# A change to a kernel

A Trainium2 kernel in Tile for eight cores. Each change is traced through the code before it is run; then its result is given, and at the end why.

## The inputs

From the reference program:

~~~python
D_MODEL = 2048
BATCH = 1
SEQ = 1024
DEPTH = 1
ATT_HEAD_DIM = D_MODEL // 16
ATT_HEADS = 8
ATT_KV_HEADS = 2
ATT_WIDTH = ATT_HEADS * ATT_HEAD_DIM
ATT_KV_WIDTH = ATT_KV_HEADS * ATT_HEAD_DIM
WINDOW = 128
ATT_BLOCK = 128
ROPE_THETA = 10000.0
M_HEADS = 4
M_V_DIM = D_MODEL // 8
M_QK_DIM = M_V_DIM // 2
M_WIDTH = M_HEADS * M_V_DIM
M_QK_WIDTH = M_HEADS * M_QK_DIM
M_CHUNK = 64
MIX_WIDTH = ATT_WIDTH + M_WIDTH
IN_SIZES = (ATT_WIDTH, ATT_KV_WIDTH, ATT_KV_WIDTH, M_QK_WIDTH, M_QK_WIDTH, M_WIDTH, M_WIDTH, 4 * M_HEADS)
IN_WIDTH = ATT_WIDTH + 2 * ATT_KV_WIDTH + 2 * M_QK_WIDTH + 2 * M_WIDTH + 4 * M_HEADS
N_EXPERTS = 16
EXPERT_FF = D_MODEL // 2
CAPACITY_FACTOR = 2
EPS = 1e-6
kernel_name = "hymba_style_swa_mlstm_ec_moe_encoder"
_drawn_inputs = setup_float32
def setup_float32(seed: int = 0) -> dict:
    key = jax.random.key(0)
    ks = jax.random.split(key, 16)
    f32 = jnp.float32
    nrm = lambda k, shape, scale: jax.random.normal(k, shape, f32) * scale
    f_bias = jnp.linspace(3.0, 6.0, M_HEADS, dtype=f32)
    gate_noise = nrm(ks[5], (DEPTH, 4, M_HEADS), 0.1)
    b_gates = gate_noise + jnp.stack([jnp.zeros((M_HEADS,), f32), jnp.zeros((M_HEADS,), f32), f_bias, f_bias])[None]
    return {
        "x": nrm(ks[0], (BATCH, SEQ, D_MODEL), 1.0),
        "c": nrm(ks[1], (BATCH, D_MODEL), 1.0),
        "w_ada": nrm(ks[2], (DEPTH, D_MODEL, 6 * D_MODEL), 0.5 * D_MODEL ** -0.5),
        "b_ada": nrm(ks[3], (DEPTH, 6 * D_MODEL), 0.01),
        "w_in": nrm(ks[4], (DEPTH, D_MODEL, IN_WIDTH), D_MODEL ** -0.5),
        "b_gates": b_gates,
        "q_gain": 1.0 + nrm(ks[6], (DEPTH, ATT_HEAD_DIM), 0.1),
        "k_gain": 1.0 + nrm(ks[7], (DEPTH, ATT_HEAD_DIM), 0.1),
        "sink": nrm(ks[8], (DEPTH, ATT_HEADS), 1.0),
        "m_gain": 1.0 + nrm(ks[9], (DEPTH, M_WIDTH), 0.1),
        "w_out": nrm(ks[10], (DEPTH, MIX_WIDTH, D_MODEL), MIX_WIDTH ** -0.5),
        "w_router": nrm(ks[11], (DEPTH, D_MODEL, N_EXPERTS), D_MODEL ** -0.5),
        "w_gate": nrm(ks[12], (DEPTH, N_EXPERTS, D_MODEL, EXPERT_FF), D_MODEL ** -0.5),
        "w_up": nrm(ks[13], (DEPTH, N_EXPERTS, D_MODEL, EXPERT_FF), D_MODEL ** -0.5),
        "w_down": nrm(ks[14], (DEPTH, N_EXPERTS, EXPERT_FF, D_MODEL), EXPERT_FF ** -0.5),
    }
def setup_float32(seed=0):
    import zlib
    import numpy as np
    out = dict(_drawn_inputs(seed))
    spreads = {}
    factors = {'b_ada': 5.603, 'q_gain': 8.0, 'k_gain': 8.0, 'sink': 8.0, 'm_gain': 4.556}
    for name, (base, spread) in spreads.items():
        noise = np.random.default_rng([zlib.crc32(name.encode()), seed]).standard_normal(out[name].shape)
        drawn = base * np.exp(spread * noise) if base else spread * noise
        out[name] = __import__('jax').numpy.asarray(drawn.astype(out[name].dtype))
    for name, factor in factors.items():
        out[name] = (out[name] * factor).astype(out[name].dtype)
    return out
def setup_inputs():
    return {k: jnp.asarray(v).astype(jnp.bfloat16) for k, v in setup_float32(0).items()}
~~~

## The kernel

This version passes the check below. Parts that the changes do not touch are left out, as marked.

~~~python
import numpy as np
import ml_dtypes
import concourse.bass as bass
from concourse import mybir
from concourse.libnrt import (
    TRN2_NUM_CORES_PER_NODE, PhysicalAddress, get_dma_mask_from_physical, logical_to_physical_core_id,
)
from concourse.kernels.custom_comms.mesh import tile_mesh_einops_device
F32 = mybir.dt.float32
BF = mybir.dt.bfloat16
AF = mybir.ActivationFunctionType
OP = mybir.AluOpType
AX = mybir.AxisListType
ALL = ("core_a", "core_b", "hbm")
GROUPS = [list(range(8))]
EPS = 1e-6
QS = 128.0 ** -0.5
NEG = -1.0e30
def input_shard_spec():
    return {
        "x": (None, ALL, None),
        "w_gate": (None, ALL, None, None),
        "w_up": (None, ALL, None, None),
        "w_down": (None, ALL, None, None),
    }
# ... lines 26 to 46 left out
def kernel(tc, ins, outs):
    nc = tc.nc
    V, S, G, PE, SP = nc.vector, nc.scalar, nc.gpsimd, nc.tensor, nc.sync
# ... lines 50 to 59 left out
    def coll(out, in_, pat, kind, stream):
        tile_mesh_einops_device(tc, out, in_, replica_groups=GROUPS, stream=stream, **{kind: pat})
# ... lines 62 to 93 left out
    h2all_d = nc.dram_tensor("h2all", [1024, 2048], BF)
    modsend_d = nc.dram_tensor("modsend", [1024], BF)
    modall_d = nc.dram_tensor("modall", [8 * 1024], BF)
# ... lines 97 to 99 left out
    ):
        KB = 1024
        def bt(shape, dt, off, name):
            return big.tile(shape, dt, offset=off, name=name)
        idb = cp.tile([128, 2, 128], BF, name="idb")
        ident, onesb = idb[:, 0, :], idb[:, 1, :]
        cf = cp.tile([128, 5, 128], F32, name="cf")
        iota = cp.tile([128, 1], F32, name="iota")
        mhalf = cp.tile([128, 4], F32, name="mhalf")
        V.memset(mhalf[:], -0.5)
        one1 = cp.tile([1, 1], F32, name="one1")
        V.memset(one1[:], 1.0)
        modT = cp.tile([128, 8, 4], F32, name="modT")
# ... lines 113 to 117 left out
        payp = tc.sbuf_pool(name="payp", bufs=1, side="right")
        paypool = payp.__enter__()
        payload = paypool.tile([128, 8, 258], BF, name="payload", tag="payload")
        cbc = tc.sbuf_pool(name="cb", bufs=1, side="right")
        cbp = cbc.__enter__()
        cg = cbp.tile([128, 8, 128], BF, name="cg")
        sg = cbp.tile([128, 8, 128], BF, name="sg")
        sink = cp.tile([128, 1], F32, name="sink")
        wr = cp.tile([128, 16, 16], BF, name="wr")
        ca32 = cp.tile([128, 16], F32, name="ca32")
        wgt = cbp.tile([128, 16, 16], BF, name="wgt")
        ca = cp.tile([128, 16], BF, name="ca")
        ppc = tc.psum_pool(name="pbp", bufs=1)
        pp = ppc.__enter__()
        def ps_mm():
            return pp.tile([128, 512], F32, tag="mm", name="mm", bufs=2)
        def ps_tr():
            return pp.tile([128, 1024], BF, tag="tr", name="tr", bufs=1)
        def ps_st(dt=F32):
            return pp.tile([128, 1024 if dt == F32 else 2048], dt, tag="st", name="st", bufs=1)
        def ps_pv():
            return pp.tile([128, 512], F32, tag="pv", name="pv", bufs=2)
        def after(dma, ev):
            tc.add_manual_dep(dma.ins, ev.ins.name,
                              mybir.DependencyInfo(mybir.DependencyClass.Sync, mybir.DependencyReason.DATA),
                              reason="prefetch pacing")
        def rstd(out, ssum, n):
            G.tensor_scalar(out, ssum, 1.0 / n, EPS, OP.mult, OP.add)
            G.tensor_tensor(out, out, mhalf[:, 0:out.shape[-1]], OP.pow)
        def ada(t, ps, h0=0, nh=2):
            for k in range(16):
                PE.matmul(ps, lhsT=ca[:, k:k + 1], rhs=t[:, k, h0:h0 + nh].rearrange("p c n -> p (c n)"),
                          start=(k == 0), stop=(k == 15))
# ... lines 151 to 157 left out
        bg = cbp.tile([128, 16], BF, name="bg")
        xo = cbp.tile([128, 16, 128], BF, name="xo")
        gsb = cbp.tile([128, 8, 16], F32, name="gsb")
        qks = cbp.tile([128, 1024], BF, name="qks")
        mqk = cbp.tile([128, 2, 1024], BF, name="mqk")
        rope1 = cbp.tile([128, 2, 64], F32, name="rope1")
        gk = cbp.tile([128, 128], BF, name="gk")
        mask = cbp.tile([128, 3, 128], F32, name="mask")
        sinkb = cp.tile([128, 1], BF, name="sinkb")
        mgain = cbp.tile([128, 128], BF, name="mgain")
        bav = b_ada.rearrange("o (c n) -> o c n", c=6)
        onec = onesb[0:1, 0:1]
        with tc.sbuf_pool(name="pa", bufs=1) as pa:
            x_sb = pa.tile([128, 2048], BF, name="x_sb")
            SP.dma_start(out=x_sb[:], in_=x_d[0])
            c_sb = pa.tile([128, 16], BF, name="c_sb")
# ... lines 174 to 177 left out
            ba = pa.tile([1, 2, 256], BF, name="ba")
            SP.dma_start(out=ba[:], in_=bav[:, 0:2, bass.ds(pid * 256, 256)])
            e1 = pa.tile([128, 16], F32, name="e1")
# ... lines 181 to 185 left out
            sq = pa.tile([128, 2048], BF, name="sq")
            ss = pa.tile([128, 1], F32, name="ss")
            S.activation(sq[:], x_sb[:], AF.Square, accum_out=ss[:])
            rr = pa.tile([128, 1], F32, name="rr")
            rstd(rr[:], ss[:], 2048)
            xn = pa.tile([128, 2048], BF, name="xn")
            for h in range(2):
                V.tensor_scalar_mul(xn[:, h * 1024:(h + 1) * 1024], x_sb[:, h * 1024:(h + 1) * 1024], rr[:])
            xsend = pa.tile([128, 16, 128], BF, name="xsend")
            mps = ps_pv()
            def ada_col(j):
                for k in range(16):
                    PE.matmul(mps[:, j:j + 1], lhsT=adat[0][:, k, j // 2, (j % 2) * 128:(j % 2 + 1) * 128], rhs=ca[:, k:k + 1],
                              start=(k == 0), stop=False)
                PE.matmul(mps[:, j:j + 1], lhsT=ba[0:1, j // 2, (j % 2) * 128:(j % 2 + 1) * 128], rhs=onec, start=False, stop=True)
            def spin(n, src):
                w = ps_mm()
                for _ in range(n):
                    PE.matmul(w[:, 0:256], lhsT=ident, rhs=src, start=True, stop=True)
# ... lines 205 to 211 left out
            msend = pa.tile([128, 4], F32, name="msend")
# ... lines 213 to 220 left out
            def mod(k):
                return modT[:, k // 2, 2 + k % 2:3 + k % 2], modT[:, k // 2, k % 2:k % 2 + 1]
# ... lines 223 to 227 left out
            rope = pa.tile([128, 2, 8, 64], F32, name="rope")
            gq = pa.tile([128, 128], BF, name="gq")
            def mod_x(ks):
                for k in ks:
                    sc_, sh_ = mod(k)
                    if k % 8 in (2, 5):
                        S.activation(xT[:, :, k, :], xT[:, :, k, :], AF.Identity, bias=sh_, scale=sc_)
                    else:
                        V.tensor_scalar(xT[:, :, k, :], xT[:, :, k, :], sc_, sh_, OP.mult, OP.add)
# ... lines 237 to 240 left out
            gown = pa.tile([128, 16], F32, name="gown")
# ... lines 242 to 257 left out
            def gate_chain():
                V.tensor_tensor(gsb[:], gsb[:], bg[:].rearrange("p (o f) -> p o f", o=1).to_broadcast([128, 8, 16]), OP.add)
                gt = cbp.tile([128, 4, 8], F32, name="gt")
# ... lines 261 to 263 left out
                ab = cbp.tile([128, 16], F32, name="ab")
# ... lines 265 to 267 left out
                lf = cbp.tile([128, 16], F32, name="lf")
                V.scalar_tensor_tensor(lf[:], fz, 0.0, ab[:], OP.min, OP.subtract)
                pre = cbp.tile([128, 16], F32, name="pre")
                V.memset(pre[:], 0.0)
                zer = cbp.tile([128, 8], F32, name="zer")
# ... lines 273 to 281 left out
                Fs = cbp.tile([128, 2, 8], F32, name="Fs")
                V.tensor_copy(Fs[:], Fp[:, 0:16].rearrange("p (d b) -> p d b", d=2))
                A = cbp.tile([128, 64], F32, name="A")
# ... lines 285 to 290 left out
                AT = cbp.tile([64, 128], F32, name="AT")
                V.tensor_copy(AT[:], atp[0:64, 0:128])
                R1 = cbp.tile([64, 128], F32, name="R1")
# ... lines 294 to 296 left out
                bm = cbp.tile([64, 1], F32, name="bm")
# ... lines 298 to 302 left out
                bmr = cbp.tile([1, 64], F32, name="bmr")
                V.tensor_copy(bmr[:], bmp[0:1, 0:64])
                px = cbp.tile([1, 64], F32, name="px")
# ... lines 306 to 311 left out
                pxc = cbp.tile([64, 1], F32, name="pxc")
                V.tensor_copy(pxc[:], pxp[0:64, 0:1])
                MR = cbp.tile([64, 128], F32, name="MR")
                V.tensor_scalar_max(MR[:], R1[:], pxc[:])
                yield
                NB = bt([128, 2, 8, 128], F32, 0, "NB")
# ... lines 318 to 328 left out
                thr = cbp.tile([128, 2, 8], F32, name="thr")
# ... lines 330 to 346 left out
            kvs = cbp.tile([128, 4, 128], BF, name="kvs")
            mv = cbp.tile([128, 8, 132], BF, name="mv")
# ... lines 349 to 351 left out
            def kv_mm():
                kvq["ps"] = pp.tile([128, 512], F32, tag="gv", name="kvp", bufs=1)
                for k in range(16):
                    PE.matmul(kvq["ps"][:], lhsT=xo[:, k, :], rhs=wkv[:, k, :], start=(k == 0), stop=(k == 15))
                    if k in (5, 11):
                        next(chain)
                ck = pa.tile([128, 2, 128], F32, name="ck")
                for h in range(2):
                    V.tensor_tensor(ck[:, 0, h * 64:(h + 1) * 64], rope1[:, 0], gk[:, h * 64:(h + 1) * 64], OP.mult)
                V.scalar_tensor_tensor(ck[:, 1, 0:64], rope1[:, 1], -1.0, gk[:, 64:128], OP.mult, OP.mult)
                V.tensor_tensor(ck[:, 1, 64:128], rope1[:, 1], gk[:, 0:64], OP.mult)
                kvq["ck"] = ck
            def kv_post():
                kvp, ck = kvq["ps"], kvq["ck"]
                ss2 = pa.tile([128, 2], F32, name="ss2k")
                kr = pa.tile([128, 2, 128], F32, name="kr")
                ktok = pa.tile([128, 2, 128], BF, name="ktok")
# ... lines 369 to 379 left out
            def kv_tail():
                tr = ps_tr()
                for z in range(2):
                    PE.transpose(tr[:, z * 128:(z + 1) * 128], kvq["ktok"][:, z, :], ident)
                V.tensor_copy(kvs[:, 0:2, :], tr[:, 0:256].rearrange("p (z t) -> p z t", z=2))
                coll(kvr[:], kvs[:], "R p z f -> S p R z f", "repeat", "kv")
# ... lines 386 to 395 left out
            gf = pa.tile([128, 2, 128], F32, name="gf")
# ... lines 397 to 400 left out
                gv = gf[:, 0, h * 64:(h + 1) * 64].rearrange("p (o f) -> p o f", o=1).to_broadcast([128, 8, 64])
                gw = gf[:, 1, (1 - h) * 64:(2 - h) * 64].rearrange("p (o f) -> p o f", o=1).to_broadcast([128, 8, 64])
                V.tensor_tensor(cg[:, :, h * 64:(h + 1) * 64], rope[:, 0], gv, OP.mult)
                V.tensor_tensor(sg[:, :, h * 64:(h + 1) * 64], rope[:, 1], gw, OP.mult)
        def pass2(b, ps, k0, k1):
            for k in range(k0, k1):
                ev = PE.matmul(ps[:, 0:384], lhsT=xT[:, b, k, :], rhs=wl[:, k, 128:512], start=(k == 0), stop=(k == 15))
            return ev
        wov = w_out.rearrange("(k p) n -> p k n", p=128)
        wg_v = [ins["w_gate"][0, e].rearrange("(k p) f -> p k f", p=128) for e in range(2)]
        wu_v = [ins["w_up"][0, e].rearrange("(k p) f -> p k f", p=128) for e in range(2)]
        wd_v = [ins["w_down"][0, e].rearrange("(k p) f -> p k f", p=128) for e in range(2)]
        def load_w(view, off, name, nk, nf, evs=()):
            if off is None:
                t = s4p.tile([128, nk, nf], BF, name=name, tag=name)
            else:
                t = bt([128, nk, nf], BF, off, name)
            for q in range(4):
                d = SP.dma_start(out=t[:, q * nk // 4:(q + 1) * nk // 4, :], in_=view[:, q * nk // 4:(q + 1) * nk // 4, :])
                if q < len(evs):
                    after(d, evs[q])
            return t
        with (
            tc.sbuf_pool(name="pb", bufs=1) as pb,
            tc.sbuf_pool(name="pb2", bufs=2) as pb2,
        ):
            adat.append(bt([128, 16, 2, 256], BF, O3 + 16 * KB, "ada1"))
            adat.append(bt([128, 16, 2, 256], BF, 48 * KB, "ada2"))
            kvl = pb.tile([128, 8, 2, 128], BF, name="kvl")
            W = pb.tile([128, 8, 9, 128], BF, name="W")
            sig = pb.tile([128, 8, 128], BF, name="sig")
            V.tensor_copy(sink[:], sinkb[:])
            mgh = pb.tile([128, 128], F32, name="mgh")
            V.tensor_scalar_mul(mgh[:], mgain[:], 0.5)
            qT = pb.tile([128, 1024], BF, name="qT")
            ssq = pb.tile([128, 8], F32, name="ssq")
            pre_chunks = []
            for c2 in (2, 1):
                for h in range(2):
                    pre_chunks.append((adat[c2][:, :, h, :], ada_v[:, :, c2 * 2 + h, bass.ds(pid * 256, 256)]))
            for c in (1, 2, 3, 4, 5, 6, 7):
                pre_chunks.append((c, wov[:, c * 2:c * 2 + 2, :]))
            def prefetch(ev, n=1):
                for _ in range(n):
                    if pre_chunks:
                        o_, i_ = pre_chunks.pop(0)
                        if isinstance(o_, int):
                            wo[o_] = bt([128, 2, 2048], BF, o_ * 8 * KB, f"wo{o_}")
                            o_ = wo[o_][:]
                        d = SP.dma_start(out=o_, in_=i_)
                        if ev is not None:
                            after(d, ev)
            br = pb.tile([1, 1024], BF, name="br")
            gvb = {}
            def gemv(c2, j0=0, j1=4):
                if not gvb:
                    gvb[0] = pp.tile([128, 512], F32, tag="gv", name="gv", bufs=1)
                for j in range(j0, j1):
                    o = gvb[0][:, (c2 - 1) * 4 + j:(c2 - 1) * 4 + j + 1]
                    for k in range(16):
                        PE.matmul(o, lhsT=adat[c2][:, k, j // 2, (j % 2) * 128:(j % 2 + 1) * 128], rhs=ca[:, k:k + 1],
                                  start=(k == 0), stop=False)
                    f = (c2 - 1) * 512 + j * 128
                    PE.matmul(o, lhsT=br[0:1, f:f + 128], rhs=onec, start=False, stop=True)
            def gemv_out():
                mc = pb.tile([128, 8], F32, name="mc")
                V.tensor_copy(mc[:], gvb[0][:, 0:8])
                mt = pp.tile([128, 512], F32, tag="gv", name="mt", bufs=1)
                PE.transpose(mt[0:8, 0:128], mc[:], cf[:, 0, :])
                mr = pb.tile([8, 128], BF, name="mr")
                S.copy(mr[:], mt[0:8, 0:128])
                SP.dma_start(out=modsend_d[:].rearrange("(j n) -> j n", j=8), in_=mr[:])
            def mlstm_d(j):
                D = pb2.tile([128, 9, 128], BF, name="D")
                if j > 0:
                    S.activation(D[:, 0:j, :], NB[:, 1, 0:j, :], AF.Exp, bias=A[:, 32 + j:33 + j], scale=-1.0)
                S.activation(D[:, j:8, :], NB[:, 0, j:8, :], AF.Exp, bias=A[:, j:j + 1], scale=-1.0)
                S.activation(D[:, 8, :], NB[:, 1, j, :], AF.Exp, bias=A[:, 32 + j:33 + j], scale=-1.0)
                G.affine_select(D[:, j, :], D[:, j, :], pattern=[[1, 128]], compare_op=OP.is_ge, fill=0.0, base=0,
                                channel_multiplier=-1)
                G.affine_select(D[:, 8, :], D[:, 8, :], pattern=[[-1, 128]], compare_op=OP.is_ge, fill=0.0, base=0,
                                channel_multiplier=1)
                return D
            def mlstm_st(j):
                st = ps_st()
                for h in range(2):
                    PE.matmul(st[:, h * 512:(h + 1) * 512], lhsT=mqk[:, 1, j * 128:(j + 1) * 128],
                              rhs=mqk[:, 0, h * 512:(h + 1) * 512], start=True, stop=True)
                return st
            def mlstm_w(j, st, D):
                V.scalar_tensor_tensor(W[:, j, 0:8, :], st[:].rearrange("p (b t) -> p b t", b=8), QS, D[:, 0:8, :], OP.mult, OP.mult)
                V.scalar_tensor_tensor(W[:, j, 8, :], st[:, j * 128:(j + 1) * 128], QS, D[:, 8, :], OP.mult, OP.mult)
            def post2(b, ps):
                ss1 = pb2.tile([128, 1], F32, name="ss1")
                junk = pb2.tile([128, 128], BF, name="junk")
                S.activation(junk[:], ps[:, 128:256], AF.Square, accum_out=ss1[:])
                S.copy(mv[:, b, 0:128], ps[:, 0:128])
                th = pb2.tile([128, 128], F32, name="th")
                ev = S.activation(th[:], ps[:, 256:384], AF.Tanh, scale=0.5)
                rstd(ss1[:], ss1[:], 128)
                return lambda: post2b(b, ps, ss1, th, ev)
            def post2b(b, ps, ss1, th, ev):
                r1 = pb2.tile([128, 128], F32, name="r1")
                r2 = pb2.tile([128, 128], F32, name="r2")
                rk = pb2.tile([128, 128], BF, name="rk")
                V.scalar_tensor_tensor(r1[:], ps[:, 128:256], ss1[:], cg[:, b, :], OP.mult, OP.mult)
                V.scalar_tensor_tensor(r2[:, 0:64], ps[:, 192:256], ss1[:], sg[:, b, 0:64], OP.mult, OP.mult)
                V.scalar_tensor_tensor(r2[:, 64:128], ps[:, 128:192], ss1[:], sg[:, b, 64:128], OP.mult, OP.mult)
                (V if b in (0, 1, 7) else G).tensor_tensor(rk[:], r1[:], r2[:], OP.add)
                V.scalar_tensor_tensor(sig[:, b, :], th[:], 1.0, mgh[:], OP.add, OP.mult)
                return rk, ev
            def q_tr(b, rk):
                tr = ps_tr()
                PE.transpose(tr[:, 0:128], rk[:], ident)
                V.tensor_copy(qT[:, b * 128:(b + 1) * 128], tr[:, 0:128])
            def span(n):
                lo, hi = max(n - 1, 0), min(n + 1, 7)
                return lo, hi - lo + 1
            def att_a1(n):
                lo, nk = span(n)
                L = nk * 128
                mo_ = lo - (n - 1)
                sp = ps_pv()
                for q in range(nk):
                    PE.matmul(sp[:, q * 128:(q + 1) * 128], lhsT=qT[:, n * 128:(n + 1) * 128], rhs=kvl[:, lo + q, 0, :],
                              start=True, stop=True)
                return sp
            def att_a2(n, sp):
                lo, nk = span(n)
                L = nk * 128
                mo_ = lo - (n - 1)
                sm = pb2.tile([128, 384], F32, name="sm")
                mx = pb2.tile([128, 1], F32, name="mx")
                V.tensor_tensor_reduce(sm[:, 0:L], sp[:, 0:L], mask[:, mo_:mo_ + nk, :].rearrange("p a b -> p (a b)"),
                                       1.0, sink[:], OP.add, OP.max, mx[:])
                V.tensor_scalar_mul(mx[:], mx[:], -1.0)
                P = pb2.tile([128, 384], BF, name="P")
                rs = pb2.tile([128, 2], F32, name="rs")
                def acts():
                    S.activation(P[:, 0:L], sm[:, 0:L], AF.Exp, bias=mx[:], accum_out=rs[:, 0:1])
                    S.activation(rs[:, 1:2], sink[:], AF.Exp, bias=mx[:])
                def fin():
                    ri = pb2.tile([128, 1], F32, name="ri")
                    V.tensor_tensor(ri[:], rs[:, 0:1], rs[:, 1:2], OP.add)
                    V.reciprocal(ri[:], ri[:])
                    fev[n] = V.tensor_scalar_mul(P[:, 0:L], P[:, 0:L], ri[:])
                    return P
                return acts, fin
            def att_b(n, P):
                lo, nk = span(n)
                L = nk * 128
                tr = ps_tr()
                for q in range(nk):
                    PE.transpose(tr[:, q * 128:(q + 1) * 128], P[:, q * 128:(q + 1) * 128], ident)
                PT = pb2.tile([128, 384], BF, name="PT")
                V.tensor_copy(PT[:, 0:L], tr[:, 0:L])
                return PT
            def att_c(n, PT):
                lo, nk = span(n)
                po = ps_pv()
                for q in range(nk):
                    PE.matmul(po[:, 0:128], lhsT=kvl[:, lo + q, 1, :], rhs=PT[:, q * 128:(q + 1) * 128],
                              start=(q == 0), stop=(q == nk - 1))
                return S.copy(payload[:, n, 0:128], po[:, 0:128])
            def o1(p):
                if p % 2 == 0:
                    t = ps_st()
                    pvs = [t[:, 0:512], t[:, 512:1024]]
                else:
                    pvs = [ps_mm()[:], ps_mm()[:]]
                ii = (2 * p, 2 * p + 1)
                for i, pv2 in zip(ii, pvs):
                    pf, pbk = pv2[:, 0:256], pv2[:, 256:512]
                    for j in range(i + 1):
                        PE.matmul(pf[:, 0:129], lhsT=W[:, j, i, :], rhs=mv[:, j, 0:129], start=(j == 0), stop=(j == i))
                    for j in range(i, 8):
                        PE.matmul(pbk[:, 0:129], lhsT=W[:, j, 8 if j == i else i, :], rhs=mv[:, j, 0:129], start=(j == i), stop=(j == 7))
                def fin():
                    dens = [pv2.rearrange("p (d f) -> p d f", d=2)[:, :, 128] for pv2 in pvs]
                    dns = [pb2.tile([128, 2], F32, name=f"dn{p % 2}") for _ in ii]
                    for z, i in enumerate(ii):
                        V.scalar_tensor_tensor(dns[z][:], dens[z], -1.0, thr[:, :, i], OP.mult, OP.max)
                    for z in range(2):
                        V.tensor_tensor(dns[z][:], dens[z], dns[z][:], OP.max)
                    for z in range(2):
                        V.reciprocal(dns[z][:], dns[z][:])
                    h1s = [pb2.tile([128, 128], F32, name=f"h1{p % 2}") for _ in ii]
                    for z in range(2):
                        ev = S.mul(h1s[z][:], pvs[z][:, 0:128], dns[z][:, 0:1])
                    osts[p] = (pvs, dns, h1s)
                    return ev
                return fin
            def o2(p):
                pvs, dns, h1s = osts[p]
                hms = [pb2.tile([128, 128], F32, name="r2" if p % 2 else "r1") for _ in range(2)]
                for z in range(2):
                    V.scalar_tensor_tensor(hms[z][:], pvs[z][:, 256:384], dns[z][:, 1:2], h1s[z][:], OP.mult, OP.add)
                hgs[p] = []
                for z in range(2):
                    i = 2 * p + z
                    junk2 = pb2.tile([128, 128], BF, name="junk")
                    S.activation(junk2[:], hms[z][:], AF.Square, accum_out=ssq[:, i:i + 1])
                    hg = pb2.tile([128, 128], BF, name=f"hg{p % 2}")
                    (V if p == 3 else G).tensor_tensor(hg[:], hms[z][:], sig[:, i, :], OP.mult)
                    hgs[p].append(hg)
            def o3(p):
                tr = ps_tr()
                for z in range(2):
                    PE.transpose(tr[:, z * 128:(z + 1) * 128], hgs[p][z][:], ident)
                return V.tensor_copy(payload[:, 2 * p:2 * p + 2, 128:256], tr[:, 0:256].rearrange("p (z t) -> p z t", z=2))
            fev = {}
            rks, Ps, PTs, hgs, sts, Ds, sps, pss, osts, obank = {}, {}, {}, {}, {}, {}, {}, {}, {}, {}
            def in_(n):
                return 0 <= n < 8
            for it in range(0, 8):
                pss[it] = ps_mm()
                ev = pass2(it, pss[it], 0, 8)
                if it == 0:
                    after(SP.dma_start(out=iota[:], in_=iota_d[:]), ev)
                    SP.dma_start(out=wr[:], in_=ins["w_router"][0].rearrange("(k p) e -> p k e", p=128))
                    SP.dma_start(out=mask[:], in_=mask_d[:])
                    SP.dma_start(out=br[:].rearrange("o (c n) -> o c n", c=4), in_=bav[:, 2:6, bass.ds(pid * 256, 256)])
                    prefetch(None, 2)
                    pass2(it, pss[it], 8, 16)
                    sts[0] = mlstm_st(0)
                    continue
                post = post2(it - 1, pss[it - 1])
                if it == 1:
                    Ds[0] = mlstm_d(0)
                if it == 2:
                    rks[1], ev = post()
                mlstm_w(it - 1, sts[it - 1], Ds[it - 1])
                if it == 1:
                    rks[0], ev = post()
                    V.tensor_copy(kvl[:], kvr[:].rearrange("p r (z h) f -> p r z h f", z=2)[:, :, :, bass.ds(kvh, 1), :]
                                  .rearrange("p r z o f -> p r z (o f)"))
                if it >= 3:
                    acts, fin = att_a2(it - 3, sps[it - 3])
                    acts()
                Ds[it] = mlstm_d(it)
                if it > 2:
                    rks[it - 1], ev = post()
                prefetch(ev, 2 if it in (1, 2, 3, 7) else 1 if it == 4 else 0)
                if it >= 4:
                    PTs[it - 4] = att_b(it - 4, Ps[it - 4])
                if it >= 3:
                    Ps[it - 3] = fin()
                if it == 2:
                    q_tr(0, rks[0])
                pass2(it, pss[it], 8, 16)
                sts[it] = mlstm_st(it)
                if it >= 2:
                    sps[it - 2] = att_a1(it - 2)
                if 3 <= it < 7:
                    gemv(2, it - 3, it - 2)
                if it == 7:
                    gemv(1, 0, 1)
                if it >= 2:
                    q_tr(it - 1, rks[it - 1])
                if it >= 4:
                    att_c(it - 4, PTs[it - 4])
            def spin_c(n, src):
                w = pp.tile([128, 512], F32, tag="gv", name="warm", bufs=1)
                for _ in range(n):
                    PE.matmul(w[:], lhsT=ident, rhs=src[:, 0:512], start=True, stop=True)
            post = post2(7, pss[7])
            mlstm_w(7, sts[7], Ds[7])
            acts5, fin5 = att_a2(5, sps[5])
            acts5()
            PTs[4] = att_b(4, Ps[4])
            gemv(1, 1, 4)
            rks[7], ev = post()
            sps[6] = att_a1(6)
            hot = ps_st()
            for _ in range(5):
                PE.matmul(hot[:, 0:512], lhsT=ident, rhs=qT[:, 0:512], start=True, stop=True)
            gemv_out()
            coll(modall_d[:], modsend_d[:], "R c -> S (R c)", "repeat", "m2")
            modb = bt([128, 3, 8, 256], BF, O3 + 16 * KB, "modb")
            x_sb = bt([128, 2048], BF, O3 + 28 * KB, "x_sb2")
            mod_v = modall_d[:].rearrange("(r c n) -> c r n", r=8, c=4)
            SP.dma_start(out=x_sb[:], in_=x_d[0])
            wo[0] = bt([128, 2, 2048], BF, 0, "wo0")
            after(SP.dma_start(out=wo[0][:, 0, :], in_=wov[:, 0, :]), ev)
            att_c(4, PTs[4])
            Ps[5] = fin5()
            q_tr(7, rks[7])
            for _ in range(2):
                PE.matmul(hot[:, 0:512], lhsT=ident, rhs=qT[:, 0:512], start=True, stop=True)
            acts6, fin6 = att_a2(6, sps[6])
            acts6()
            PTs[5] = att_b(5, Ps[5])
            sps[7] = att_a1(7)
            d0 = o1(0)
            acts7, fin7 = att_a2(7, sps[7])
            Ps[6] = fin6()
            acts7()
            after(SP.dma_start(out=wo[0][:, 1, :], in_=wov[:, 1, :]), fev[6])
            for c in (0, 2, 1):
                SP.dma_start(out=modb[:, c], in_=mod_v[c].partition_broadcast(128))
            d0()
            PTs[6] = att_b(6, Ps[6])
            Ps[7] = fin7()
            o2(0)
            d1 = o1(1)
            d1()
            att_c(5, PTs[5])
            PTs[7] = att_b(7, Ps[7])
            d2 = o1(2)
            o2(1)
            d2()
            att_c(6, PTs[6])
            d3 = o1(3)
            d3()
            o2(2)
            att_c(7, PTs[7])
            o3(0)
            o3(1)
            spin_c(2, qT)
            o2(3)
            spin_c(2, qT)
            o3(2)
            V.tensor_copy(payload[:, :, 256], ssq[:])
            V.tensor_tensor(payload[:, :, 257], ssq[:], payload[:, :, 256], OP.subtract)
            spin_c(2, qT)
            o3(3)
            spin_c(2, qT)
        ppc.__exit__(None, None, None)
        cbc.__exit__(None, None, None)
        s4c = tc.sbuf_pool(name="s4", bufs=1)
        s4p = s4c.__enter__()
        with (
            tc.sbuf_pool(name="pd", bufs=1) as pd,
            tc.psum_pool(name="pdp", bufs=1) as pp,
        ):
            def bank(dt=F32):
                return pp.tile([128, 512 if dt == F32 else 1024], dt, tag="bk", name="bk", bufs=4)
            tok = pd.tile([128, 1024], F32, name="tok")
            iota_i = G.iota(tok[:], [[1, 1024]], base=0, channel_multiplier=0, allow_small_or_imprecise_dtypes=True)
            gate = pd.tile([128, 2], F32, name="gate")
            idx = pd.tile([128, 2], mybir.dt.uint32, name="idx")
            g2 = pd.tile([128, 2, 128], BF, name="g2")
            mix = pd.tile([128, 8, 258], BF, name="mix", tag="C4")
            coll(mix[:], payload[:], "R p S f -> S p R f", "rearrange", "mix")
            mb = modb[:].rearrange("p c r n -> p c (r n)")
            sc2 = pd.tile([128, 2048], BF, name="sc2", tag="B4")
            V.tensor_scalar_add(sc2[:], mb[:, 2, :], 1.0)
            h2T = pd.tile([128, 16, 128], BF, name="h2T", tag="A4")
            def to_T(src, a, b):
                tp = bank(BF)
                for k in range(a // 128, b // 128):
                    PE.transpose(tp[:, k * 128 - a:(k + 1) * 128 - a], src[:, k * 128:(k + 1) * 128], ident)
                S.copy(h2T[:, a // 128:b // 128, :], tp[:, 0:b - a].rearrange("p (j t) -> p j t", t=128))
            def route(ps, a, b):
                for k in range(a // 128, b // 128):
                    PE.matmul(ps, lhsT=h2T[:, k, :], rhs=wr[:, k, :], start=(k == 0), stop=(k == 15))
            def spin(n):
                for _ in range(n):
                    ev = PE.matmul(warm, lhsT=ident, rhs=x_sb[:, 0:512], start=True, stop=True)
                return ev
            affT = pd.tile([128, 128], F32, name="affT")
            V.memset(affT[:], 0.0)
            lg_ps = pp.tile([128, 1024], F32, tag="rk", name="lg", bufs=2)
            c0_ps = pp.tile([128, 1024], F32, tag="rk", name="c0", bufs=2)
            warm = c0_ps[:, 512:1024]
            ev_w = spin(4)
            for m in range(4):
                to_T(mb[:, 1], m * 512, (m + 1) * 512)
            sq4 = pd.tile([128, 4], F32, name="sq4")
            sqm = pd.tile([128, 16], F32, name="sqm")
            ev_mix = V.tensor_copy(sqm[:].rearrange("p (s f) -> p s f", f=2), mix[:, :, 256:258])
            after(iota_i, ev_mix)
            V.tensor_reduce(sq4[:], sqm[:].rearrange("p (m g) -> p m g", m=4), AX.X, OP.add)
            rstd(sq4[:], sq4[:], 256)
            wg0 = load_w(wg_v[0], O2, "wg0", 16, 1024, [ev_w])
            wu0 = s4p.tile([128, 16, 1024], BF, name="wu0", tag="wu0")
            def load_wu0(k0, k1, ev=None):
                d = SP.dma_start(out=wu0[:, k0:k1, :], in_=wu_v[0][:, k0:k1, :])
                if ev is not None:
                    after(d, ev)
            for k in (0, 4, 8):
                load_wu0(k, k + 4)
            load_wu0(12, 15)
            dg = pd.tile([128, 4, 128], F32, name="dg", tag="equ0")
            for m in range(4):
                V.tensor_scalar_mul(dg[:, m, :], cf[:, 0, :], sq4[:, m:m + 1])
            ms = pd.tile([128, 8, 128], BF, name="ms", tag="equ1")
            ssd = pd.tile([128, 5], F32, name="ssd")
            junk = pd.tile([128, 512], BF, name="junkd", tag="ob", bufs=2)
            x1 = pd.tile([128, 2048], F32, name="x1", tag="x1")
            u = bt([128, 2048], BF, O3 + 8 * KB, "u")
            cols = [(0, 512), (512, 1024), (1024, 1536), (1536, 1792), (1792, 2048)]
            def proj(po, n, k0, k1):
                a, b = cols[n]
                for k in range(k0, k1):
                    lh = mix[:, k, 0:128] if k < 8 else ms[:, k - 8, :]
                    PE.matmul(po[:, 0:b - a], lhsT=lh, rhs=wo[k // 2][:, k % 2, a:b], start=(k == 0), stop=(k == 15))
            def evac(po, n):
                a, b = cols[n]
                tmp = pd.tile([128, 512], F32, name="tmp", tag="tmp", bufs=2)
                V.tensor_tensor(tmp[:, 0:b - a], po[:, 0:b - a], mb[:, 0, a:b], OP.mult)
                V.tensor_tensor(x1[:, a:b], tmp[:, 0:b - a], x_sb[:, a:b], OP.add)
                V.tensor_tensor(u[:, a:b], x1[:, a:b], sc2[:, a:b], OP.mult)
                S.activation(junk[:, 0:b - a], x1[:, a:b], AF.Square, accum_out=ssd[:, n:n + 1])
            po0, po1 = bank(), bank()
            proj(po0, 0, 0, 8)
            proj(po1, 1, 0, 8)
            rb = bank()
            PE.matmul(rb[:], lhsT=cf[:, 3, :], rhs=dg[:].rearrange("p m t -> p (m t)"), start=True, stop=True)
            for m in range(4):
                V.tensor_tensor(ms[:, 2 * m:2 * m + 2, :], mix[:, 2 * m:2 * m + 2, 128:256],
                                rb[:, m * 128:(m + 1) * 128].rearrange("p (o t) -> p o t", o=1).to_broadcast([128, 2, 128]), OP.mult)
            route(c0_ps[:, 0:16], 0, 2048)
            c0 = pd.tile([128, 16], F32, name="c0s")
            V.tensor_copy(c0[:], c0_ps[:, 0:16])
            po2 = bank()
            proj(po2, 2, 0, 8)
            proj(po0, 0, 8, 16)
            evac(po0, 0)
            proj(po1, 1, 8, 16)
            evac(po1, 1)
            proj(po2, 2, 8, 14)
            to_T(u, 0, 512)
            proj(po2, 2, 14, 16)
            evac(po2, 2)
            po3 = bank()
            proj(po3, 3, 0, 10)
            to_T(u, 512, 1024)
            route(lg_ps[:, 0:16], 0, 512)
            proj(po3, 3, 10, 16)
            evac(po3, 3)
            po4 = bank()
            proj(po4, 4, 0, 12)
            to_T(u, 1024, 1536)
            route(lg_ps[:, 0:16], 512, 1024)
            proj(po4, 4, 12, 16)
            to_T(u, 1536, 1792)
            evac(po4, 4)
            route(lg_ps[:, 0:16], 1024, 1792)
            spin(4)
            to_T(u, 1792, 2048)
            route(lg_ps[:, 0:16], 1792, 2048)
            r2 = pd.tile([128, 1], F32, name="r2d")
            V.tensor_reduce(r2[:], ssd[:], AX.X, OP.add)
            rstd(r2[:], r2[:], 2048)
            h2 = pd.tile([128, 2048], BF, name="h2", tag="h2")
            lg = pd.tile([128, 16], F32, name="lgs")
            V.scalar_tensor_tensor(lg[:], lg_ps[:, 0:16], r2[:], c0[:], OP.mult, OP.add)
            nm = pd.tile([128, 1], F32, name="nm")
            V.tensor_reduce(nm[:], lg[:], AX.X, OP.max, negate=True)
            tmp = pd.tile([128, 512], F32, name="tmp", tag="tmp", bufs=2)
            S.activation(tmp[:], u[:, 1536:2048], AF.Identity, scale=r2[:])
            G.tensor_tensor(h2[:, 1536:2048], tmp[:], mb[:, 1, 1536:2048], OP.add)
            aff = pd.tile([128, 16], F32, name="aff")
            rsum = pd.tile([128, 1], F32, name="rsum")
            S.activation(aff[:], lg[:], AF.Exp, bias=nm[:], accum_out=rsum[:])
            V.scalar_tensor_tensor(h2[:, 0:512], u[:, 0:512], r2[:], mb[:, 1, 0:512], OP.mult, OP.add)
            V.reciprocal(rsum[:], rsum[:])
            ev_a = V.tensor_scalar_mul(aff[:], aff[:], rsum[:])
            affr = pd.tile([128, 8, 2], F32, name="affr")
            coll(affr[:], aff[:].rearrange("p (s f) -> p s f", f=2), "R p S f -> S p R f", "rearrange", "aff")
            for n in (1, 2):
                sl = slice(n * 512, (n + 1) * 512)
                after(V.scalar_tensor_tensor(h2[:, sl], u[:, sl], r2[:], mb[:, 1, sl], OP.mult, OP.add), ev_a)
            coll(h2all_d[:].rearrange("(r p) d -> p r d", p=128), h2[:], "R p d -> S p R d", "repeat", "h2")
            wd0 = bt([128, 8, 2048], BF, O0, "wd0")
            def load_wd0(q0, q1, ev=None):
                for q in range(q0, q1):
                    d = SP.dma_start(out=wd0[:, q * 2:q * 2 + 2, :], in_=wd_v[0][:, q * 2:q * 2 + 2, :])
                    if ev is not None:
                        after(d, ev)
                        ev = None
            arows, eqs = [], []
            spin(9)
            at_ps = bank()
            PE.transpose(at_ps[0:16, 0:128], affr[:].rearrange("p b e -> p (b e)"), cf[:, 0, :])
            load_wu0(15, 16, V.tensor_copy(affT[0:16, :], at_ps[0:16, 0:128]))
            for e in range(2):
                arow = bt([128, 1024], F32, O3 + e * 4 * KB, f"arow{e}")
                for h in range(2):
                    ar = bank()
                    for q in range(4):
                        r = (h * 4 + q) * 2 + e
                        PE.matmul(ar[:, q * 128:(q + 1) * 128], lhsT=cf[:, 0, r:r + 1].to_broadcast([128, 128]), rhs=affT[:],
                                  start=True, stop=True)
                    S.copy(arow[:, h * 512:(h + 1) * 512], ar[:])
                equ = pd.tile([128, 8, 128], BF, name=f"equ{e}", tag=f"equ{e}")
                arows.append(arow)
                eqs.append(equ)
                if e == 0:
                    eq = pd.tile([128, 8, 128], F32, name="eq", tag="C4")
                    for b in range(8):
                        G.tensor_scalar(eq[:, b, :], arow[:, b * 128:(b + 1) * 128], affr[:, b, e:e + 1], None, OP.is_equal)
                    G.tensor_tensor(equ[:], eq[:], cf[:, 4:5, :].to_broadcast([128, 8, 128]), OP.mult)
            x1b = bt([128, 2048], BF, O3 + 28 * KB, "x1b")
            S.copy(x1b[:], x1[:])
            xeT = pd.tile([128, 2, 16, 128], BF, name="xeT", tag="x1")
            xrs = []
            fi = pd.tile([128, 2], F32, name="fi")
            fi2 = pd.tile([128, 2], F32, name="fi2")
            rks_ = {}
            def rank(e, b0, b1):
                if b0 == 0:
                    rks_[e] = pp.tile([128, 1024], F32, tag="rk", name="rk_ps", bufs=2)
                rk_ps, arow = rks_[e], arows[e]
                for b in range(b0, b1):
                    gi = e * 8 + b
                    Gm = bt([128, 1024], BF, O3 + 12 * KB + (gi % 8) * 2 * KB, f"Gm{gi}")
                    a = affr[:, b, e:e + 1]
                    ev = V.tensor_scalar(Gm[:, 0:(b + 1) * 128], arow[:, 0:(b + 1) * 128], a, None, OP.is_lt)
                    if b < 7:
                        V.tensor_scalar(Gm[:, (b + 1) * 128:], arow[:, (b + 1) * 128:], a, None, OP.is_le)
                    for h in range(2):
                        PE.matmul(rk_ps[:, h * 512:(h + 1) * 512], lhsT=onesb, rhs=Gm[:, h * 512:(h + 1) * 512],
                                  start=(b == 0), stop=False)
                if b1 < 8:
                    return ev
                if e == 1:
                    for b in range(8):
                        V.scalar_tensor_tensor(eqs[1][:, b, :], arow[:, b * 128:(b + 1) * 128], affr[:, b, 1:2], cf[:, 4, :],
                                               OP.is_equal, OP.mult)
                for h in range(2):
                    PE.matmul(rk_ps[:, h * 512:(h + 1) * 512], lhsT=onesb,
                              rhs=eqs[e][:, h * 4:(h + 1) * 4, :].rearrange("p b t -> p (b t)"), start=False, stop=True)
                jk = bt([128, 1024], F32, O3 + 8 * KB, f"jk{e}")
                V.scalar_tensor_tensor(jk[:], rk_ps[:], iota[:], tok[:], OP.is_equal, OP.mult, accum_out=fi[:, e:e + 1])
                V.tensor_copy(idx[:, e:e + 1], fi[:, e:e + 1])
                xr = pd.tile([128, 2048], BF, name=f"xr{e}", tag="A4" if e == 0 else "B4")
                G.indirect_dma_start(out=xr[:], out_offset=None, in_=h2all_d[:],
                                     in_offset=bass.IndirectOffsetOnAxis(ap=idx[:, e:e + 1], axis=0))
                xrs.append(xr)
            def gates(e):
                jk2 = bt([128, 1024], F32, O3 + 8 * KB, f"jk2{e}")
                V.scalar_tensor_tensor(jk2[:], rks_[e][:], iota[:], arows[e][:], OP.is_equal, OP.mult, accum_out=gate[:, e:e + 1])
            def xe_tr(e):
                if e == 0:
                    chunks = [(bank(BF)[:], 0, 4), (bank(BF)[:], 4, 8), (bank(BF)[:], 8, 16)]
                else:
                    t = pp.tile([128, 2048], BF, tag="rk", name="xt", bufs=2)
                    chunks = [(t[:, 0:1024], 0, 8), (t[:, 1024:2048], 8, 16)]
                for tp, k0, k1 in chunks:
                    for k in range(k0, k1):
                        PE.transpose(tp[:, (k - k0) * 128:(k - k0 + 1) * 128], xrs[e][:, k * 128:(k + 1) * 128], ident)
                for tp, k0, k1 in chunks:
                    S.copy(xeT[:, e, k0:k1, :], tp[:, 0:(k1 - k0) * 128].rearrange("p (j c) -> p j c", c=128))
            hts = pd.tile([128, 2, 8, 128], BF, name="hts", tag="h2")
            def gate_up(e, wg, wu, mid=None, tail=None):
                gb, ub = [bank(), bank()], [bank(), bank()]
                for bk_, w in ((gb, wg), (ub, wu)):
# ... lines 950 to 952 left out
                    if bk_ is gb:
                        if mid is not None:
                            mid()
                        sls = [pd.tile([128, 512], F32, name="sl_", tag="tmp", bufs=2) for _ in range(2)]
# ... lines 957 to 960 left out
                hid = pd.tile([128, 1024], BF, name="hid", tag="equ0")
# ... lines 962 to 969 left out
            def a2a_half(dst, src, h, stream):
                coll(dst[:, h], src[:, h * 1024:(h + 1) * 1024].rearrange("p (s c) -> p s c", s=8), "R p S c -> S p R c",
                     "rearrange", f"{stream}{h}")
            def down(e, wd):
                yt = pd.tile([128, 2048], BF, name="yt", tag="A4" if e == 0 else "B4")
                yr = pd.tile([128, 2, 8, 128], BF, name="yr0", tag="C4") if e == 0 else bt([128, 2, 8, 128], BF, O0, "yr1")
                pds = {}
                def dmm(n, k0, k1):
                    if k0 == 0:
                        pds[n] = bank()
                    for k in range(k0, k1):
                        PE.matmul(pds[n][:], lhsT=hts[:, e, k, :], rhs=wd[:, k, n * 512:(n + 1) * 512], start=(k == 0), stop=(k == 7))
# ... lines 982 to 1002 left out
            idxA = pd.tile([128, 8, 2], F32, name="idxA")
            x1s = paypool.tile([128, 8, 258], BF, name="x1s", tag="payload")[:].rearrange("p a b -> p (a b)")[:, 0:2048] \
# ... lines 1005 to 1010 left out
            def load_wg1(q0, q1, ev=None):
                for q in range(q0, q1):
                    d = SP.dma_start(out=wg1[:, q * 4:q * 4 + 4, :], in_=wg_v[1][:, q * 4:q * 4 + 4, :])
                    if ev is not None:
                        after(d, ev)
                        ev = None
            load_wg1(0, 1)
            def mid0():
                rank(1, 5, 8)
                gates(0)
                ev = V.tensor_copy(fi2[:], fi[:])
                gates(1)
                load_wg1(1, 4, ev)
                coll(idxA[:], fi2[:], "R p f -> S p R f", "repeat", "idx")
# ... lines 1025 to 1027 left out
            selA = s4p.tile([128, 8, 2, 1024], BF, name="selA", tag="wu0")
# ... lines 1029 to 1037 left out
            def acc(h, b):
                if b % 4 == 0 and h == 0 or b >= 4 and h == 1:
                    cbs[h, b] = pp.tile([128, 8, 128], F32, tag="rk", name=f"cb{h}{b}", bufs=2)
                else:
                    cbs[h, b] = bank()[:].rearrange("p (z c) -> p z c", z=4)
                combine(0, h, b, b + 2)
            def combine(e, h, b0, b1):
                for blk in range(b0, b1):
                    for r in range(8):
                        PE.matmul(cbs[h, b0][:, blk - b0, :], lhsT=selA[:, r, e, blk * 128:(blk + 1) * 128], rhs=yrs[e][:, h, r, :],
                                  start=(e == 0 and r == 0 and blk == b0), stop=(e == 1 and r == 7 and blk == b1 - 1))
# ... lines 1049 to 1055 left out
            def finish(h, b0, b1):
# ... lines 1057 to 1059 left out
                tmp = pd.tile([128, 512], F32, name="tmp", tag="tmp", bufs=2)
                tv = tmp[:, 0:n * 128].rearrange("p (z c) -> p z c", z=n)
                V.tensor_tensor(tv, cbs[h, b0][:, 0:n, :], g2[:, h:h + 1, :].to_broadcast([128, n, 128]), OP.mult)
                ob = pd.tile([128, 4, 128], BF, name="ob", tag="ob", bufs=2)
# ... lines 1064 to 1081 left out
~~~

## The check

Each version is built for the chip and then run in the instruction-level simulator with its race detector on. The run must end, and the outputs must be finite and agree with the reference within bounds. A version can fail by a data race, a semaphore race, a deadlock, NaN or inf, wrong values, a read of memory that it has not written, or a refusal by the build. The simulator fills memory that was never written with NaN and refuses most reads of bytes that still belong to an earlier tile. Tile gives a tile its slot at its first write; tiles of one tag take their slots in the order in which the code first writes them, while other ready work may be reordered; a deadlock over slots is found when the kernel is built.

## Change 1, to the kernel above

~~~diff
--- before.py
+++ after.py
@@ -714,17 +714,15 @@
             d3()
             o2(2)
             att_c(7, PTs[7])
+            o2(3)
             o3(0)
             o3(1)
             spin_c(2, qT)
-            o2(3)
-            spin_c(2, qT)
             o3(2)
+            o3(3)
             V.tensor_copy(payload[:, :, 256], ssq[:])
             V.tensor_tensor(payload[:, :, 257], ssq[:], payload[:, :, 256], OP.subtract)
-            spin_c(2, qT)
-            o3(3)
-            spin_c(2, qT)
+            spin_c(3, qT)
         ppc.__exit__(None, None, None)
         cbc.__exit__(None, None, None)
         s4c = tc.sbuf_pool(name="s4", bufs=1)
~~~

### Trace

1. Hunk lines, in order.
   - `o2(3)` moves up, from after the first `spin_c(2, qT)` to directly after `att_c(7, PTs[7])`. It touches tags `r2`, `junk`, `hg1` (pool `pb2`, two slots each), column pairs of `ssq`, and the `mm` PSUM tiles, `dns` and `h1s` kept in `osts[3]`.
   - `o3(3)` moves up, ahead of the two `payload` column writes. It touches tag `tr` (one slot) and `payload[:, 6:8, 128:256]`.
   - Four `spin_c(2, qT)` calls become one `spin_c(3, qT)` at the end. It touches tag `gv` (one slot) and reads `qT`.

2. Inputs of the moved `o2(3)`. `d3 = o1(3)` and `d3()` run before it; `d3` sets `osts[3] = (pvs, dns, h1s)`. Since p = 3 is odd, `pvs` are two `mm` tiles. Nothing between `d3()` and the new place writes those tiles: `o2(2)` reads `osts[2]`, which is the `st` tile, and `att_c(7)` takes `pv`. `sig[:, 6:8, :]` was written by the `post()` calls for blocks 6 and 7. All inputs exist under their names.

3. Slots of `r2` and `junk`. With p = 3, `hms` takes two `r2` tiles. The previous two are from `o2(1)`, whose last readers are `S.activation(junk2...)` and `G.tensor_tensor(hg...)` of p = 1. Those need two `hg1` slots, both free at the first use. `junk` goes two at a time and is released by its own activation. Neither tag waits on later code.

4. Slots of `hg1`. `o2(1)` fills both. Their only readers are the transposes in `o3(1)`, which now stands after `o2(3)`. So the first write of the third `hg1` tile, `(V if p == 3 else G).tensor_tensor(hg[:], ...)` on the Vector engine, needs a slot that later code frees. Could that be a cycle?

5. Chain by hand. hg1 tile 3 needs transpose `o3(1)` z = 0. That transpose needs the sole `tr` slot, freed by the `V.tensor_copy(payload[:, 0:2, 128:256], ...)` of `o3(0)`. That copy needs the transposes of `o3(0)`, which read `hgs[0]` and need `tr` from `att_b(7)`, copied out earlier. The data and slot edges end there: no edge leads back to hg1 tile 3.

6. The remaining edge would be Vector queue order, since the copy of `o3(0)` follows the hg write in code. An emitted queue with hg first would hang, as the Vector queue is strict FIFO. However, a tile gets its slot at its first write, and other ready work may be reordered. The copy writes `payload`, not a new tile of tag `hg1`, so tag order does not bind it. It can be placed on the Vector queue while the hg write lacks a slot. The `tr` order `att_b(7)`, `o3(0)`, `o3(1)`, `o3(2)`, `o3(3)` is kept.

7. A comparable wait on another engine: `o2(2)` writes hg0 tiles 3 and 4 on GpSimd before `o3(0)` frees them, in both versions. That shows a slot freed by later code can be expressed, but nothing later on GpSimd there feeds the release, so it does not settle step 6 by itself. Step 6 rests on ready work passing a write that has no slot.

8. `o3(2)` and `o3(3)`. `o3(2)` reads `hgs[2]`, written by GpSimd once `o3(0)` is done; its `tr` comes after the copy of `o3(1)`. `o3(3)` reads `hgs[3]`, written after `o3(1)`. Both dictionaries are filled before they are read, and the sequence drains.

9. `payload` and `ssq`. Columns 128:256 come from `o3`, 256 and 257 from `ssq`; they are disjoint. All eight `ssq` columns are written by the Square activations of `o2(0..3)`, all earlier in code. The second write reads column 256 after the first. Tile's tracking orders these across engines and the later `coll(mix[:], payload[:], ...)`.

10. The spins. Each writes a `gv` tile with `start=True, stop=True` and 512 fp32 columns, one bank; nobody reads it. The removed calls carried no data and no wait. The earlier `gv` use, `mt`, ends with `S.copy(mr[:], ...)`. `qT` is still live inside `pb`. The Trainium skill's TensorE page makes idle gaps lower the clock, which affects time and not values.

11. No shape, operand, size or arithmetic changed, so wrong values, NaN and space have no source. The riskiest access is the Vector write of hg1 tile 3 ahead of `o3(0)`'s copy; the acyclic chain of step 5, with `return V.tensor_copy(payload[:, 2 * p:2 * p + 2, 128:256], ...)` free to go first, closes it. A build deadlock would be the failure if the scheduler held the Vector queue at that write. The forecast is a pass.

Verdict before the run: it passes the check (chance of passing: 69 in 100).

### Result

The version deadlocked.

~~~text
concourse.bass_interp.DeadlockException: Deadlock detected!
Tile x1s_2137 (needed by I-2142, InstRemoteDMABroadcastHostgenTriggerAnt from custom_comms/mesh.py::135) is waiting for a slot of tag 'payload' of pool 'payp' (bufs=1); all of that tag's slots are held by payload_121.
Tile tr_1654 (needed by I-1655, InstMatmult from kernel.py::609) is waiting for a slot of tag 'tr' (without tag= or offset=, a tile's tag is its name) of pool 'pbp' (bufs=1); all of that tag's slots are held by tr_1650.
Tile hg1_1644 (needed by I-1645, InstTensorTensor from kernel.py::604) is waiting for a slot of tag 'hg1' (without tag= or offset=, a tile's tag is its name) of pool 'pb2' (bufs=2); all of that tag's slots are held by hg1_1567, hg1_1571.
If the tiles on a line above must be live at the same time, raise bufs= for their tag or give some of them another tag.
Core 0, ins I-1649, InstTensorTensor from kernel.py::604 deadlocked waiting for instruction I-1645, InstTensorTensor from kernel.py::604 to start in instruction I-1649
Core 0, ins I-1653, InstTensorCopy from kernel.py::610 deadlocked waiting for instruction I-1649, InstTensorTensor from kernel.py::604 to start in instruction I-1653
Core 0, ins I-1656, InstMatmult from kernel.py::609 deadlocked waiting for instruction I-1655, InstMatmult from kernel.py::609 to start in instruction I-1656
Core 0, ins I-1657, InstTensorCopy from kernel.py::610 deadlocked waiting for instruction I-1655, InstMatmult from kernel.py::609 to complete in instruction I-1657
Core 0, ins I-1657, InstTensorCopy from kernel.py::610 deadlocked waiting for instruction I-1656, InstMatmult from kernel.py::609 to complete in instruction I-1657
Core 0, ins I-1657, InstTensorCopy from kernel.py::610 deadlocked waiting for instruction I-1653, InstTensorCopy from kernel.py::610 to start in instruction I-1657
Core 0, ins I-1659, InstMatmult from kernel.py::665 deadlocked waiting for instruction I-1656, InstMatmult from kernel.py::609 to start in instruction I-1659
[cut]
~~~

## Trying a fix

`hg1_1644`, wanted by I-1645, is the first `hg` of the moved `o2(3)`; `hg1_1567` and `hg1_1571` are the two of `o2(1)`, and only the transposes of `o3(1)` release them. The first of these, I-1655, wants `tr_1654` while `tr_1650` of `o3(0)` holds the one `tr` slot. Its copy I-1653 waits for I-1649, the second `hg` write, to start, and I-1649 waits for I-1645: Vector queue order closes the ring that step 6 thought open. The `payload` line is a consequence; the list is cut. The move of `o2(3)` above both `o3(0)` and `o3(1)` set it off. This repair supplies slots not freed by `o3(1)`. Tag `rk` has two of the same shape, last read by `q_tr(6)` and `q_tr(7)`, well before; this keeps the new order and adds no space. `hg0` waits only on `o3(0)`, with GpSimd outside that chain.

~~~diff
--- before.py
+++ after.py
@@ -601,5 +601,5 @@
                     junk2 = pb2.tile([128, 128], BF, name="junk")
                     S.activation(junk2[:], hms[z][:], AF.Square, accum_out=ssq[:, i:i + 1])
-                    hg = pb2.tile([128, 128], BF, name=f"hg{p % 2}")
+                    hg = pb2.tile([128, 128], BF, name="rk" if p == 3 else f"hg{p % 2}")
                     (V if p == 3 else G).tensor_tensor(hg[:], hms[z][:], sig[:, i, :], OP.mult)
                     hgs[p].append(hg)
~~~

Both Vector writes of `o2(3)` now find `rk` slots whose readers stand earlier on the Tensor queue, so the copies of `o3(0)` and `o3(1)` follow and `tr` drains. Eight `rk` tiles come before the two new ones, all bf16 of 128 columns, so the pool does not grow. What remains is a second wait hidden by the first, such as over `r2`, `junk` or `hg0`; the first two trace back to earlier code and `hg0` waits only on `o3(0)`, so the risk is small. Chance of passing: 90 in 100.

The patched version passed the check.

The run confirms that the new order of `o2(3)` builds once its `hg` tiles leave `hg1`; the patched version was not run on a chip. The patch cures the fault and keeps the whole change. Its price is a wait of those writes for `q_tr(6)` and `q_tr(7)`, both earlier in code. Placing `o2(3)` directly after `o3(1)`, which was not run, would take back nearly all of its move.

## Why change 1 failed

A tile of a full tag waits for a slot, and while its first write waits, the message shows the later Vector instructions waiting behind it in code order. This order, for these instructions in this kernel, comes from the message; no copy was moved ahead of the blocked write. In the kernel before the change, `o2(3)` stood after `o3(1)`, so the release of both `hg1` slots needed nothing behind its writes.

On a chip. The build stops while the instructions are being ordered, so no program exists and nothing reaches a chip.

The trace in hindsight. Step 6 went wrong. Step 4 had asked the right question, but step 6 closed it with "It can be placed on the Vector queue while the hg write lacks a slot". That takes "may be reordered" to hold for the Vector queue, which in this kernel keeps code order. The printed lines held the slots and engines of the ring: `bufs=1` on `tr`, two `pb2` slots, `V if p == 3`, and `V.tensor_copy` in `o3`.

Step 7 compared `o2(2)`, whose write is on GpSimd, so nothing that the release of its slots needs stands behind it on that engine. Step 8's "the sequence drains" and step 11's "free to go first" rest on step 6 and are false. The chain of step 5 is acyclic over data and slot edges, as it says, but that did not settle the question.

Step 1 also misread the diff: three `spin_c(2, qT)` calls go, one stays after `o3(1)`, and `spin_c(3, qT)` is added. The matmul count falls from 8 to 5. That has no part in the failure.

To carry over. When a change moves the first write of a tile ahead of the code that frees its tag's slots, and the writing engine is held to code order, as under `tc.manual_schedule`, add that order to the slot chain. If an instruction that the release needs stands later on that same engine, as the `o3(0)` copy did on Vector, do not count on the scheduler to move it ahead.
